# Hybrid transformer block: windowed attention, bidirectional retention, gated feed-forward, in split fp32

A Trainium2 kernel in Tile, and a series of changes to it. Each change is traced through the code, then its result is given.

Each fp32 operand of the large products is split into a float32r high part and a remainder, and `passes` adds three PE matmuls per product into one PSUM bank. Weight granules are loaded by DMA into `raw`, split into `wh` and `wl`, and consumed in the FFN by `gate_up` and `down` and before it by `step`, which walks `seq` and is interleaved by `fill` and `need` with Python generators for retention, attention and query work. The retention states sit in `kv` tiles, the attention softmax subtracts the maximum of each row's window and sink, and the outputs are written back into `X_hi` and `X_lo` for the output projection and the FFN. Every tile comes from a tagged pool, whose slots and semaphores Tile manages. The wrappers around the four engines ask for program order up to the start of the FFN, after which the scheduler is free.

## The inputs

The reference program's inputs, by name, type and shape:

~~~text
x: float32 [1, 1024, 1024]
attn_norm_w: float32 [1, 1024]
w_in: float32 [1, 1024, 2816]
q_norm_w: float32 [1, 64]
k_norm_w: float32 [1, 64]
attn_sink: float32 [1, 8]
ret_log_decay_fwd: float32 [1, 8]
ret_log_decay_bwd: float32 [1, 8]
ret_norm_w: float32 [1, 512]
w_out: float32 [1, 1024, 1024]
ffn_norm_w: float32 [1, 1024]
w_gate: float32 [1, 1024, 2816]
w_up: float32 [1, 1024, 2816]
w_down: float32 [1, 2816, 1024]
~~~

## The kernel

This version passes the check below.

~~~python
from contextlib import ExitStack
import numpy as np
import concourse.bass as bass
import concourse.tile as tile
from concourse import mybir
from concourse._compat import with_exitstack
F32 = mybir.dt.float32
F32R = mybir.dt.float32r
AF = mybir.ActivationFunctionType
ALU = mybir.AluOpType
AX = mybir.AxisListType
PSUM = bass.MemoryType.PSUM
P = 128
S = 1024
DM = 1024
NT = S // P
HD = 64
NF = 22
EPS = 1e-6
NEG = -1e30
W_BUFS = 10
RAW_BUFS = 4
MM_BUFS = 3
AX_BUFS = 5
FILL_A = 5
WIDE = 2
SLOTS = {"kr": 8, "kv": 4, "y": 8, "t1": 2, "t2": 2, "t3": 2, "t4": 2, "t5": 2, "t6": 2, "t7": 3, "t8": 3, "t9": 2}
@with_exitstack
def hymba_block(ctx, tc, x, xT, cst, prm, retw, ffnw, wqkv, wkv, wout, wg, wu, wd, out):
    nc = tc.nc
    pinned = [False]
    class Engine:
        def __init__(self, eng):
            self.eng = eng
        def __getattr__(self, name):
            fn = getattr(self.eng, name)
            def issue(*args, **kw):
                ins = fn(*args, **kw)
                if pinned[0]:
                    tc.keep_in_program_order(ins)
                return ins
            return issue
    pe, act, dve, pool = (Engine(e) for e in (nc.tensor, nc.scalar, nc.vector, nc.gpsimd))
    const = ctx.enter_context(tc.tile_pool(name="const", bufs=1))
    wp = ctx.enter_context(tc.tile_pool(name="wp", bufs=1))
    up = ctx.enter_context(tc.tile_pool(name="up", bufs=1))
    st = ctx.enter_context(tc.tile_pool(name="st", bufs=3))
    pp = ctx.enter_context(tc.tile_pool(name="pp", bufs=1, space=PSUM))
    def f32(ap):
        return ap.bitcast(F32)
    def U(name, tag, dt=F32):
        return up.tile([P, 512], dt, name=name, tag=tag, bufs=SLOTS[tag])
    def mm_ps(name):
        return pp.tile([P, 512], F32, name=name, tag="mm", bufs=MM_BUFS)
    def ax_ps(name):
        return pp.tile([P, 512], F32, name=name, tag="ax", bufs=AX_BUFS)
    def bc(ap, pos, n):
        v = ap.unsqueeze(pos)
        shape = list(v.shape)
        shape[pos] = n
        return v.broadcast_to(shape)
    ident = const.tile([P, P], F32, name="ident")
    cosT = const.tile([P, NT, HD], F32, name="cosT")
    sinT = const.tile([P, NT, HD], F32, name="sinT")
    mask = const.tile([P, 3 * P], F32, name="mask")
    idx = const.tile([P, 4], F32, name="idx")
    anw = const.tile([P, 8], F32, name="anw")
    prmt = const.tile([P, 280], F32, name="prmt")
    retw_dm = const.tile([P, DM], F32, name="retw_dm", tag="c4")
    retw_t = retw_dm[:, 0:512]
    mhalf = const.tile([P, 8], F32, name="mhalf")
    rstd = const.tile([P, 8], F32, name="rstd")
    rstd8 = const.tile([P, 8], F32, name="rstd8")
    r2 = const.tile([P, 8], F32, name="r2")
    ssq = const.tile([P, 8], F32, name="ssq")
    ld = const.tile([P, 2, 8], F32, name="ld")
    xi = const.tile([P, 8, 2], F32, name="xi")
    ze = const.tile([P, 2, 8], F32, name="ze")
    gall = const.tile([P, 2, 8], F32, name="gall")
    gt = const.tile([P, 2, 4], F32, name="gt")
    X_hi = const.tile([P, NT, 8, P], F32R, name="X_hi")
    X_lo = const.tile([P, NT, 8, P], F32R, name="X_lo")
    nc.sync.dma_start(anw[:], cst[:, 1796:1804])
    A, B, C, D, O = "a", "b", "c", "d", "o"
    src = {(A, 0): wqkv[0], (B, 0): wqkv[1], (A, 1): wqkv[2], (B, 1): wqkv[3], (C, 0): wkv, (D, 0): wqkv[4],
           (O, 0): wout[0], (O, 1): wout[1]}
    chunks = list(src)
    granules, first_granule = [], {}
    for c in chunks:
        first_granule[c] = len(granules)
        granules += [src[c][i] for i in range(src[c].shape[0])]
    ffn_first = len(granules)
    for f in range(NF):
        granules += [w[f, i] for w in (wg, wu) for i in range(2)]
        if f % 2:
            granules += [wd[f - 1 + i // 2, i % 2] for i in range(4)]
    seq = []
    for c in chunks:
        n = WIDE if seq else 3
        seq += [(c, t, k) for k in range(8) for t in range(n)] + [(c, t, k) for t in range(n, NT) for k in range(8)]
    W = []
    pos = [0]
    freed = [0]
    hold = [False]
    begun = [0]
    taken = [0]
    banks, done, blocked = {}, set(), set()
    def load_next():
        i = len(W)
        raw = wp.tile([P, 512], F32, name=f"raw{i}", tag="raw", bufs=RAW_BUFS)
        hi = wp.tile([P, 512], F32R, name=f"wh{i}", tag="wh", bufs=W_BUFS)
        lo = wp.tile([P, 512], F32R, name=f"wl{i}", tag="wl", bufs=W_BUFS)
        nc.sync.dma_start(raw[:], granules[i])
        if i < 8 and i % 2:
            dve.tensor_copy(hi[:], raw[:])
            dve.tensor_tensor(lo[:], raw[:], f32(hi[:]), op=ALU.subtract)
        elif 8 <= i < ffn_first and not hold[0]:
            act.copy(hi[:], raw[:])
            pool.tensor_tensor(lo[:], raw[:], f32(hi[:]), op=ALU.subtract)
        else:
            pool.tensor_scalar(hi[:], raw[:], 1.0, 1.0, op0=ALU.mult, op1=ALU.mult)
            pool.tensor_tensor(lo[:], raw[:], f32(hi[:]), op=ALU.subtract)
        W.append((hi, lo))
    def pump(n):
        while n and len(W) < min(len(granules), freed[0] + W_BUFS):
            load_next()
            n -= 1
    def passes(ps, lh, ll, rh, rl, first, last):
        pe.matmul(ps, lh, rh, start=first, stop=False)
        pe.matmul(ps, lh, rl, start=False, stop=False)
        pe.matmul(ps, ll, rh, start=False, stop=last)
    def step():
        c, t, k = seq[pos[0]]
        pos[0] += 1
        per = 2 if c[0] == C else 1
        g = first_granule[c] + k // per
        while len(W) <= g:
            load_next()
        if c == chunks[0] and t == 0:
            split_x(k, 0)
        if k == 0:
            banks[c, t] = mm_ps(f"{c[0]}{c[1]}_{t}")
            begun[0] += 1
        width = 512 // per
        o = (k % per) * width
        hi, lo = W[g]
        passes(banks[c, t][:, :width], X_hi[:, t, k, :], X_lo[:, t, k, :], hi[:, o:o + width], lo[:, o:o + width],
               k == 0, k == 7)
        if c == chunks[0] and t == 3:
            split_x(k, 1)
        if k == 7:
            done.add((c, t))
        if t == NT - 1 and (k + 1) % per == 0:
            freed[0] = g + 1
        if not hold[0] and pos[0] % 2 == 0:
            pump(1)
    def can_step():
        if pos[0] >= len(seq):
            return False
        c, t, k = seq[pos[0]]
        if (c[0], t, k // 4) in blocked:
            return False
        return k > 0 or begun[0] - taken[0] < MM_BUFS
    def fill(n):
        while n and can_step():
            step()
            n -= 1
    def need(c, t):
        while (c, t) not in done:
            step()
        return banks[c, t]
    def took():
        taken[0] += 1
    xs = up.tile([P, 8, 512], F32, name="xs", tag="b16", bufs=1)
    xcount = [0]
    def split_x(k, half):
        xv = xs[:, xcount[0] % 8, :]
        xcount[0] += 1
        nc.sync.dma_start(xv, xT[k][:, half * 512:half * 512 + 512])
        xv = xv.rearrange("p (t c) -> p t c", c=P)
        xh = X_hi[:, half * 4:half * 4 + 4, k, :]
        xl = X_lo[:, half * 4:half * 4 + 4, k, :]
        act.activation(xh, xv, AF.Copy, scale=anw[:, k:k + 1])
        dve.scalar_tensor_tensor(xl, xv, anw[:, k:k + 1], f32(xh), op0=ALU.mult, op1=ALU.subtract)
    def row_rms(t):
        i = xcount[0] % 8
        xcount[0] += 2
        xv = xs[:, i:i + 2, :]
        nc.sync.dma_start(xv, x[t * P:(t + 1) * P, :].rearrange("p (a c) -> p a c", a=2))
        c = slice(t, t + 1)
        act.activation(xv, xv, AF.Square, accum_out=ssq[:, c])
        dve.tensor_scalar(ssq[:, c], ssq[:, c], 1.0 / DM, EPS, op0=ALU.mult, op1=ALU.add)
        pool.tensor_tensor(rstd[:, c], ssq[:, c], mhalf[:, 0:1], op=ALU.pow)
        dve.tensor_scalar(rstd8[:, c], rstd[:, c], HD ** -0.5, None, op0=ALU.mult)
        dve.scalar_tensor_tensor(r2[:, c], rstd[:, c], 1.0 / HD, rstd[:, c], op0=ALU.mult, op1=ALU.mult)
    pinned[0] = True
    pool.memset(mhalf[:], -0.5)
    warm = const.tile([P, 1], F32, name="warm")
    def act_table(func):
        act.activation(warm[:], mhalf[:, 0:1], func)
    act_table(AF.Exp)
    hold[0] = True
    fill(24)
    hold[0] = False
    for t in range(3):
        row_rms(t)
    nc.sync.dma_start(prmt[:], prm)
    nc.sync.dma_start(idx[:], cst[:, 1792:1796])
    nc.sync.dma_start(cosT[:].rearrange("p t d -> p (t d)"), cst[:, 0:512])
    nc.sync.dma_start(sinT[:].rearrange("p t d -> p (t d)"), cst[:, 512:1024])
    nc.sync.dma_start(ident[:], cst[:, 1408:1536])
    nc.sync.dma_start(retw_t, retw)
    qw, qws, kw, kws = (prmt[:, i * HD:(i + 1) * HD] for i in range(4))
    sink = prmt[:, 256:264]
    l3 = prmt[:, 264:280].rearrange("p (f h) -> p f h", f=2)
    dve.tensor_scalar(ld[:], l3, -1.0, None, op0=ALU.mult)
    dve.tensor_tensor(ld[:], ld[:], l3, op=ALU.min)
    for fb in range(2):
        dve.tensor_scalar(xi[:, :, fb], ld[:, fb, :], idx[:, fb:fb + 1], None, op0=ALU.mult)
        dve.tensor_scalar(ze[:, fb, :], ld[:, fb, :], idx[:, 2 + fb:3 + fb], None, op0=ALU.mult)
    act.activation(xi[:], xi[:], AF.Exp)
    act.activation(ze[:], ze[:], AF.Exp)
    act.activation(gall[:], ld[:], AF.Exp, scale=float(P))
    g4 = gall[:].rearrange("p f (j two) -> p f j two", two=2)
    for par in range(2):
        dve.tensor_copy(gt[par * 64:par * 64 + 64], g4[par * 64:par * 64 + 64, :, :, par])
    def rope(outv, in_v, ct, stb, nh, name, scale=None, add=True):
        t2 = U(f"{name}_t2", "t9")
        n = nh * HD
        o3 = outv.rearrange("p (h d) -> p h d", d=HD)
        a3 = in_v.rearrange("p (h d) -> p h d", d=HD)
        t3 = t2[:, :n].rearrange("p (h d) -> p h d", d=HD)
        if scale is None:
            dve.tensor_tensor(o3, a3, bc(ct, 1, nh), op=ALU.mult)
            sw = in_v.rearrange("p (h s d) -> p h s d", s=2, d=32)[:, :, ::-1, :]
            dve.tensor_tensor(t2[:, :n].rearrange("p (h s d) -> p h s d", s=2, d=32), sw,
                              bc(stb.rearrange("p (s d) -> p s d", s=2), 1, nh), op=ALU.mult)
        else:
            dve.scalar_tensor_tensor(o3, a3, scale, bc(ct, 1, nh), op0=ALU.mult, op1=ALU.mult)
            for d0, d1 in ((0, 32), (32, 0)):
                dve.scalar_tensor_tensor(t3[:, :, d0:d0 + 32], a3[:, :, d1:d1 + 32], scale,
                                         bc(stb[:, d0:d0 + 32], 1, nh), op0=ALU.mult, op1=ALU.mult)
        finish = lambda eng: eng.tensor_tensor(outv, outv, t2[:, :n], op=ALU.add)
        if add:
            finish(dve)
        return finish
    ab = const.tile([P, 2, P], F32, name="ab")
    nc.sync.dma_start(ab[:].rearrange("p a n -> p (a n)"), cst[:, 1536:1792])
    dm = retw_dm[:, 512:1024]
    def decay_matrix(g):
        dv = dm.rearrange("p (h n) -> p h n", h=4)
        for h in range(4):
            hh = 4 * g + h
            dve.tensor_scalar(dv[:, h, :], ab[:, 0, :], ld[:, 0, hh:hh + 1], None, op0=ALU.mult)
            dve.scalar_tensor_tensor(dv[:, h, :], ab[:, 1, :], ld[:, 1, hh:hh + 1], dv[:, h, :], op0=ALU.mult, op1=ALU.add)
        act.activation(dm, dm, AF.Exp)
    def kv_phase(g, t, ps, kr, rv, KV):
        n = f"a{g}{t}"
        rope(kr, ps[:, 0:256], cosT[:, t, :], sinT[:, t, :], 4, n, rstd8[:, t:t + 1])
        act.activation(rv, ps[:, 256:512], AF.Copy, scale=rstd[:, t:t + 1])
        vz = U(f"{n}vz", "t6")
        vzv = vz[:].rearrange("p (j f q e) -> p j f q e", j=2, f=2, q=2)
        v4 = rv.rearrange("p (j q e) -> p j q e", j=2, q=2)
        for fb in range(2):
            z = ze[:, fb, 4 * g:4 * g + 4].rearrange("p (j q) -> p j q", j=2)
            dve.tensor_tensor(vzv[:, :, fb], v4, bc(z, 3, HD), op=ALU.mult)
        kh, kl = U(f"{n}kh", "t3", F32R), U(f"{n}kl", "t4", F32R)
        act.activation(kh[:, :256], kr, AF.Copy)
        vh, vl = U(f"{n}vh", "t1", F32R), U(f"{n}vl", "t2", F32R)
        act.activation(vh[:], vz[:], AF.Copy)
        dve.tensor_tensor(kl[:, :256], kr, f32(kh[:, :256]), op=ALU.subtract)
        dve.tensor_tensor(vl[:], vz[:], f32(vh[:]), op=ALU.subtract)
        yield
        pk = ax_ps(f"{n}pk")
        for j in range(2):
            passes(pk[:, j * 256:j * 256 + 256], kh[:, j * P:j * P + P], kl[:, j * P:j * P + P],
                   vh[:, j * 256:j * 256 + 256], vl[:, j * 256:j * 256 + 256], True, True)
        yield
        pkv = pk[:].rearrange("p (j f q e) -> p j f q e", j=2, f=2, q=2)
        for fb in range(2):
            slot = t if fb == 0 else 7 - t
            if slot == 7:
                continue
            for par in range(2):
                rows = slice(par * 64, par * 64 + 64)
                act.copy(KV(slot)[rows, fb], pkv[rows, :, fb, par, :])
    def kv_scan(g, KV):
        gg = bc(gt[:, :, 2 * g:2 * g + 2], 3, HD)
        for s in range(1, 7):
            tmp = st.tile([P, 2, 2, HD], F32, name=f"sc{g}{s}", tag="sc", bufs=1)
            dve.tensor_tensor(tmp[:], KV(s - 1), gg, op=ALU.mult)
            dve.tensor_tensor(KV(s), KV(s), tmp[:], op=ALU.add)
    def states(g, c, KV, BD, rv, vhl):
        bR = [BD[:, 2 + c % 2, i * 512:i * 512 + 512].rearrange("p (j q f e) -> p j q f e", j=2, q=2, f=2) for i in range(2)]
        vv = vhl[:].rearrange("p (h i e) -> p h i e", h=4, i=2)
        v4 = rv.rearrange("p (h e) -> p h e", h=4)
        act.activation(vv[:, :, 0, :], v4, AF.Copy)
        for par in range(2):
            rows = slice(par * 64, par * 64 + 64)
            for fb, slot in ((0, c - 1), (1, 6 - c)):
                if slot < 0:
                    for i in range(2):
                        pool.memset(f32(bR[i][rows, :, par, fb, :]), 0.0)
                    continue
                r = KV(slot)[rows, fb]
                act.copy(bR[0][rows, :, par, fb, :], r)
                pool.tensor_tensor(bR[1][rows, :, par, fb, :], r, f32(bR[0][rows, :, par, fb, :]), op=ALU.subtract)
        pool.tensor_tensor(vv[:, :, 1, :], v4, f32(vv[:, :, 0, :]), op=ALU.subtract)
    def ret_phase(g, c, ps, kr, vhl, BD, yv):
        n = f"r{g}{c}"
        qr = U(f"{n}qr", "t1")
        rope(qr[:, :256], ps[:, 0:256], cosT[:, c, :], sinT[:, c, :], 4, n, rstd[:, c:c + 1])
        gw = qr[:, 256:512]
        act.activation(gw, ps[:, 256:512], AF.Silu, scale=rstd[:, c:c + 1])
        pool.tensor_tensor(gw, gw, retw_t[:, g * 256:g * 256 + 256], op=ALU.mult)
        yield
        pt = ax_ps(f"{n}pt")
        for j in range(2):
            pe.transpose(pt[:, 256 + j * P:256 + j * P + P], kr[:, j * P:j * P + P], ident[:])
        for j in range(2):
            pe.transpose(pt[:, j * P:j * P + P], qr[:, j * P:j * P + P], ident[:])
        qkh, qkl = U(f"{n}qkh", "t2", F32R), U(f"{n}qkl", "t3", F32R)
        act.copy(qkh[:], pt[:])
        dve.tensor_tensor(qkl[:], pt[:], f32(qkh[:]), op=ALU.subtract)
        half = lambda a, i: BD[:, a + c % 2, i * 512:i * 512 + 512]
        bq = [half(0, i).rearrange("p (j q n) -> p j q n", j=2, q=2) for i in range(2)]
        bR = [half(2, i).rearrange("p (j q f e) -> p j q f e", j=2, q=2, f=2) for i in range(2)]
        for i, qk in ((0, qkh), (1, qkl)):
            for par in range(2):
                rows = slice(par * 64, par * 64 + 64)
                act.copy(bq[i][rows, :, par, :], f32(qk[rows, 0:256]).rearrange("p (j n) -> p j n", j=2))
        yield
        psS = ax_ps(f"{n}s")
        for j in range(2):
            k0 = 256 + j * P
            f2 = lambda v: v[:, j].rearrange("p q n -> p (q n)")
            passes(psS[:, j * 256:j * 256 + 256], qkh[:, k0:k0 + P], qkl[:, k0:k0 + P], f2(bq[0]), f2(bq[1]), True, True)
        sd, sh, sl = U(f"{n}sd", "t6"), U(f"{n}sh", "t7", F32R), U(f"{n}sl", "t8", F32R)
        dve.tensor_tensor(sd[:], psS[:], dm, op=ALU.mult)
        act.copy(sh[:], sd[:])
        psC = ax_ps(f"{n}c")
        for j in range(2):
            f3 = lambda v: v[:, j].rearrange("p q f e -> p (q f e)")
            passes(psC[:, j * 256:j * 256 + 256], qkh[:, j * P:j * P + P], qkl[:, j * P:j * P + P], f3(bR[0]), f3(bR[1]),
                   True, True)
        dve.tensor_tensor(sl[:], sd[:], f32(sh[:]), op=ALU.subtract)
        cx = U(f"{n}cx", "t5")
        cv = cx[:].rearrange("p (h f e) -> p h f e", h=4, f=2)
        dve.tensor_tensor(cv, psC[:].rearrange("p (h f e) -> p h f e", h=4, f=2), bc(xi[:, 4 * g:4 * g + 4, :], 3, HD), op=ALU.mult)
        yield
        psI = ax_ps(f"{n}i")
        for h in range(4):
            o = h * P
            pe.matmul(psI[:, o:o + P], sh[:, o:o + P], vhl[:, o:o + P], start=True, stop=False)
            pe.matmul(psI[:, o:o + P], sl[:, o:o + P], vhl[:, o:o + P], start=False, stop=True)
        yield
        dve.tensor_tensor(cx[:], cx[:], psI[:], op=ALU.add)
        y4 = yv.rearrange("p (h e) -> p h e", h=4)
        dve.tensor_tensor(y4, cv[:, :, 0, :], cv[:, :, 1, :], op=ALU.add)
        sq = cx[:, 0:256]
        act.activation(sq, yv, AF.Square)
        ss = st.tile([P, 4], F32, name=f"{n}ss", tag="ss")
        rn = st.tile([P, 4], F32, name=f"{n}rn", tag="rn")
        yield
        dve.tensor_reduce(ss[:], sq.rearrange("p (h e) -> p h e", h=4), AX.X, ALU.add)
        dve.tensor_scalar(ss[:], ss[:], 1.0 / HD, EPS, op0=ALU.mult, op1=ALU.add)
        pool.tensor_tensor(rn[:], ss[:], mhalf[:, :4], op=ALU.pow)
        yield
        dve.tensor_tensor(y4, y4, bc(rn[:], 2, HD), op=ALU.mult)
        pool.tensor_tensor(yv, yv, gw, op=ALU.mult)
    def drain(gen):
        for _ in gen:
            pass
    def go(gen):
        next(gen, None)
    Y = [None] * NT
    BD = None
    old = iter(())
    for g in range(2):
        kvt = [U(f"KV{g}{i}", "kv") for i in range(4)]
        KV = lambda s: kvt[s // 2][:].rearrange("p (s f j e) -> p s f j e", s=2, f=2, j=2)[:, s % 2]
        krv = [U(f"krv{g}{t}", "kr") for t in range(NT)]
        prev = iter(())
        for t in range(NT):
            ps = need((A, g), t)
            gen = kv_phase(g, t, ps, krv[t][:, 0:256], krv[t][:, 256:512], KV)
            go(gen)
            took()
            if g == 0 and t + 3 < NT:
                row_rms(t + 3)
            go(old)
            drain(prev)
            fill(FILL_A)
            go(gen)
            drain(old)
            if t == 2:
                decay_matrix(g)
                act_table(AF.Silu)
            if g == 0 and t >= 4:
                if t == 4:
                    BD = up.tile([P, 4, DM], F32R, name="BD", tag="b16", bufs=1)
                pool.memset(f32(BD[:, t - 4, :]), 0.0)
            prev = gen
        drain(prev)
        fill(3)
        kv_scan(g, KV)
        vhl = U(f"vhl{g}0", "t4", F32R)
        states(g, 0, KV, BD, krv[0][:, 256:512], vhl)
        for c in range(NT):
            ps = need((B, g), c)
            if g == 0:
                Y[c] = U(f"Y{c}", "y")
            gen = ret_phase(g, c, ps, krv[c][:, 0:256], vhl, BD, Y[c][:, g * 256:g * 256 + 256])
            go(gen)
            took()
            go(old)
            fill(2)
            go(gen)
            drain(old)
            fill(3)
            go(gen)
            if c + 1 < NT:
                vhl = U(f"vhl{g}{c + 1}", "t4", F32R)
                states(g, c + 1, KV, BD, krv[c + 1][:, 256:512], vhl)
            fill(2)
            go(gen)
            fill(1)
            go(gen)
            old = gen
    nc.sync.dma_start(mask[:], cst[:, 1024:1408])
    ffnw_t = const.tile([P, DM], F32, name="ffnw_t", tag="c4")
    nc.sync.dma_start(ffnw_t[:], ffnw)
    K = up.tile([P, 4, S], F32R, name="K", tag="b16", bufs=1)
    V = [U(f"V{i}", "kv", F32R) for i in range(4)]
    vview = lambda t: V[t // 2][:].rearrange("p (t g i e) -> p t g i e", t=2, g=2, i=2)[:, t % 2]
    nsink = const.tile([P, 8], F32, name="nsink")
    def key_value(t, ps):
        n = f"k{t}"
        k32 = U(f"{n}k", "t1")
        sq = k32[:, 256:384]
        act.activation(sq, ps[:, 0:P], AF.Square)
        pv = ps[:, P:256].rearrange("p (g e) -> p g e", g=2)
        vv = vview(t)
        act.activation(vv[:, :, 0, :], pv, AF.Copy, scale=rstd[:, t:t + 1])
        a = st.tile([P, 8], F32, name=f"{n}a", tag="hsa")
        b = st.tile([P, 8], F32, name=f"{n}b", tag="hsb")
        kn = k32[:, P:256]
        dve.tensor_tensor(kn.rearrange("p (g d) -> p g d", g=2), ps[:, 0:P].rearrange("p (g d) -> p g d", g=2),
                          bc(kw, 1, 2), op=ALU.mult)
        dve.tensor_reduce(a[:, :2], sq.rearrange("p (h d) -> p h d", d=HD), AX.X, ALU.add)
        dve.tensor_scalar(a[:, :2], a[:, :2], r2[:, t:t + 1], EPS, op0=ALU.mult, op1=ALU.add)
        pool.tensor_tensor(b[:, :2], a[:, :2], mhalf[:, :2], op=ALU.pow)
        dve.scalar_tensor_tensor(vv[:, :, 1, :], pv, rstd[:, t:t + 1], f32(vv[:, :, 0, :]), op0=ALU.mult, op1=ALU.subtract)
        rope(k32[:, :P], kn, cosT[:, t, :], sinT[:, t, :], 2, n)
        kk = k32[:, 0:P].rearrange("p (g d) -> p g d", g=2)
        dve.scalar_tensor_tensor(kk, kk, rstd[:, t:t + 1], bc(b[:, :2], 2, HD), op0=ALU.mult, op1=ALU.mult)
        ks = U(f"{n}ks", "t2")
        ksv = ks[:].rearrange("p (g i r d) -> p g i r d", g=2, i=2, r=2)
        for g in range(2):
            act.activation(ksv[:, g, 0].bitcast(F32R), bc(kk[:, g], 1, 2), AF.Copy)
        yield
        for g in range(2):
            dve.tensor_tensor(ksv[:, g, 1], bc(kk[:, g], 1, 2), ksv[:, g, 0], op=ALU.subtract)
        pt = ax_ps(f"{n}pt")
        for i in range(4):
            pe.transpose(pt[:, i * P:i * P + P], ks[:, i * P:i * P + P], ident[:])
        act.copy(K[:, :, t * P:t * P + P], pt[:].rearrange("p (a n) -> p a n", a=4))
    def query(t, out):
        n = f"q{t}"
        ps = need((D, 0), t)
        q32 = U(f"{n}q", "t1")
        act.activation(q32[:], ps[:], AF.Square)
        yield
        a = st.tile([P, 8], F32, name=f"{n}a", tag="hsa")
        b = st.tile([P, 8], F32, name=f"{n}b", tag="hsb")
        dve.tensor_reduce(a[:], q32[:].rearrange("p (h d) -> p h d", d=HD), AX.X, ALU.add)
        dve.tensor_scalar(a[:], a[:], r2[:, t:t + 1], EPS, op0=ALU.mult, op1=ALU.add)
        add = rope(q32[:], ps[:], cosT[:, t, :], sinT[:, t, :], 8, n, add=False)
        took()
        yield
        pool.tensor_tensor(b[:], a[:], mhalf[:], op=ALU.pow)
        add(pool)
        yield
        dve.tensor_scalar(b[:], b[:], rstd8[:, t:t + 1], -1.0, op0=ALU.mult, op1=ALU.mult)
        q3 = q32[:].rearrange("p (h d) -> p h d", d=HD)
        dve.tensor_tensor(q3, q3, bc(b[:], 2, HD), op=ALU.mult)
        qs = [U(f"{n}qs{i}", ("t2", "t3")[i]) for i in range(2)]
        qv = [q[:].rearrange("p (h i d) -> p h i d", h=4, i=2) for q in qs]
        qa = [q32[:, i * 256:i * 256 + 256].rearrange("p (h d) -> p h d", h=4) for i in range(2)]
        for i in range(2):
            act.activation(qv[i][:, :, 0, :].bitcast(F32R), qa[i], AF.Copy)
        yield
        for i in range(2):
            pool.tensor_tensor(qv[i][:, :, 1, :], qa[i], qv[i][:, :, 0, :], op=ALU.subtract)
        yield
        for i in range(2):
            pt = ax_ps(f"{n}pt{i}")
            for h in range(4):
                pe.transpose(pt[:, h * P:h * P + P], qs[i][:, h * P:h * P + P], ident[:])
            qt = U(f"{n}qT{i}", ("t4", "t5")[i], F32R)
            act.copy(qt[:], pt[:])
            out.append(qt)
    def attend(t, kv, qT, yA):
        n = f"q{t}{kv}"
        b0 = max(t - 1, 0)
        nb = min(t + 1, NT - 1) - b0 + 1
        nk = nb * P
        mo = (b0 - (t - 1)) * P
        hs = slice(4 * kv, 4 * kv + 4)
        nm, es, den = (st.tile([P, 4], F32, name=f"{n}{v}", tag=v) for v in ("nm", "es", "den"))
        pr = []
        for j in range(4):
            pss = ax_ps(f"{n}s{j}")
            for i in range(2):
                pe.matmul(pss[:, :nk], qT[kv][:, j * P:j * P + P], K[:, 2 * kv + i, b0 * P:b0 * P + nk],
                          start=i == 0, stop=i == 1)
            sm = U(f"{n}sm{j}", "kr")
            dve.tensor_tensor_reduce(sm[:, :nk], pss[:, :nk], mask[:, mo:mo + nk], 1.0, 3.0e38, ALU.add, ALU.min,
                                     accum_out=nm[:, j:j + 1])
            pr.append(sm)
        dve.tensor_tensor(nm[:], nm[:], nsink[:, hs], op=ALU.min)
        dve.tensor_tensor(es[:], nm[:], sink[:, hs], op=ALU.add)
        yield
        for j in range(4):
            act.activation(pr[j][:, :nk], pr[j][:, :nk], AF.Exp, bias=nm[:, j:j + 1], scale=-1.0,
                           accum_out=den[:, j:j + 1])
            if j == 0:
                act.activation(es[:], es[:], AF.Exp)
        yield
        dve.tensor_tensor(den[:], den[:], es[:], op=ALU.add)
        dve.reciprocal(den[:], den[:])
        for j in range(4):
            pool.tensor_scalar(pr[j][:, :nk], pr[j][:, :nk], den[:, j:j + 1], 1.0, op0=ALU.mult, op1=ALU.mult)
        yield
        fill(1)
        po = ax_ps(f"{n}o")
        ph, pl = [], []
        for b in range(nb):
            pt = ax_ps(f"{n}p{b}")
            for j in range(4):
                pe.transpose(pt[:, j * P:j * P + P], pr[j][:, b * P:b * P + P], ident[:])
            ph.append(U(f"{n}ph{b}", "t7", F32R))
            pl.append(U(f"{n}pl{b}", "t8", F32R))
            act.copy(ph[b][:], pt[:])
            dve.tensor_tensor(pl[b][:], pt[:], f32(ph[b][:]), op=ALU.subtract)
        fill(1)
        for b in range(nb):
            vv = vview(b0 + b)[:, kv].rearrange("p i e -> p (i e)")
            pe.matmul(po[:], vv, ph[b][:], start=b == 0, stop=False)
            pe.matmul(po[:], vv, pl[b][:], start=False, stop=b == nb - 1)
            if b:
                fill(1)
        yield
        own = slice(kv * HD, kv * HD + HD)
        other = slice(HD - kv * HD, P - kv * HD)
        act.copy(yA[own, :], po[other, :])
        dve.tensor_tensor(yA[own, :], yA[own, :], po[own, :], op=ALU.add)
        if kv:
            yh = X_hi[:, t, 0:4, :].rearrange("p j n -> p (j n)")
            yl = X_lo[:, t, 0:4, :].rearrange("p j n -> p (j n)")
            act.activation(yh, yA[:], AF.Copy)
            pool.tensor_tensor(yl, yA[:], f32(yh), op=ALU.subtract)
            blocked.discard((O, t, 0))
    def ret_rows(t):
        pt = ax_ps(f"py{t}")
        for j in range(4):
            pe.transpose(pt[:, j * P:j * P + P], Y[t][:, j * P:j * P + P], ident[:])
        yh = X_hi[:, t, 4:8, :].rearrange("p j n -> p (j n)")
        yl = X_lo[:, t, 4:8, :].rearrange("p j n -> p (j n)")
        act.copy(yh, pt[:])
        dve.tensor_tensor(yl, pt[:], f32(yh), op=ALU.subtract)
        blocked.discard((O, t, 1))
    blocked.update((O, t, i) for t in range(NT) for i in range(2))
    prev = iter(())
    for t in range(NT):
        ps = need((C, 0), t)
        gen = key_value(t, ps)
        if t == 0:
            dve.tensor_scalar(nsink[:], sink, -1.0, None, op0=ALU.mult)
        go(gen)
        took()
        drain(old)
        fill(5)
        drain(prev)
        fill(3)
        prev = gen
    act_table(AF.Exp)
    qTs = [[] for _ in range(NT)]
    queries = [query(t, qTs[t]) for t in range(NT)]
    pool.tensor_tensor(cosT[:], cosT[:], bc(qw, 1, NT), op=ALU.mult)
    pool.tensor_tensor(sinT[:], sinT[:], bc(qws, 1, NT), op=ALU.mult)
    for t in range(2):
        for _ in range(5):
            go(queries[t])
        fill(4)
        if t == 0:
            drain(prev)
    hold[0] = True
    yAs = {}
    def group(i):
        if i >= 2 * NT:
            return iter(())
        t, kv = divmod(i, 2)
        if kv == 0:
            yAs[t] = U(f"q{t}yA", "t6")
        return attend(t, kv, qTs[t], yAs[t])
    go(queries[0])
    cur = group(0)
    for _ in range(3):
        go(cur)
        fill(2)
    go(queries[1])
    go(queries[2])
    old = iter(())
    for i in range(2 * NT):
        t, kv = divmod(i, 2)
        q = queries[t + 2] if t + 2 < NT else iter(())
        nxt = group(i + 1)
        go(nxt)
        drain(old)
        go(cur)
        go(nxt)
        if kv == 0 and 0 < t and t + 1 < NT:
            go(queries[t + 1])
        go(q)
        go(nxt)
        go(q)
        if kv == 1 and t + 3 < NT:
            go(queries[t + 3])
        if i >= 8:
            ret_rows(i - 8)
        pump(1)
        old, cur = cur, nxt
    drain(old)
    hold[0] = False
    act_table(AF.Silu)
    H = [[None, None] for _ in range(NT)]
    hss = const.tile([P, NT, 2], F32, name="hss")
    hr = const.tile([P, NT], F32, name="hr")
    def residual(t, ch):
        cs = slice(ch * 512, ch * 512 + 512)
        xr = U(f"xr{t}_{ch}", "t4")
        nc.sync.dma_start(xr[:], x[t * P:(t + 1) * P, cs])
        ps = need((O, ch), t)
        h = U(f"h{t}_{ch}", ("kr", "y")[ch])
        H[t][ch] = h
        dve.tensor_tensor(h[:], ps[:], xr[:], op=ALU.add)
        took()
        sq = U(f"hsq{t}_{ch}", "t9")
        act.activation(sq[:], h[:], AF.Square, accum_out=hss[:, t, ch:ch + 1])
    def norm_rows(t):
        dve.tensor_tensor(hr[:, t:t + 1], hss[:, t, 0:1], hss[:, t, 1:2], op=ALU.add)
        dve.tensor_scalar(hr[:, t:t + 1], hr[:, t:t + 1], 1.0 / DM, EPS, op0=ALU.mult, op1=ALU.add)
        pool.tensor_tensor(hr[:, t:t + 1], hr[:, t:t + 1], mhalf[:, 0:1], op=ALU.pow)
        hn = [U(f"hn{t}_{a}", ("t1", "t2")[a]) for a in range(2)]
        for a in range(2):
            dve.scalar_tensor_tensor(hn[a][:], H[t][a][:], hr[:, t:t + 1], ffnw_t[:, a * 512:a * 512 + 512],
                                     op0=ALU.mult, op1=ALU.mult)
        yield
        for a in range(2):
            pt = ax_ps(f"pm{t}_{a}")
            for j in range(4):
                pe.transpose(pt[:, j * P:j * P + P], hn[a][:, j * P:j * P + P], ident[:])
            mh = X_hi[:, t, 4 * a:4 * a + 4, :].rearrange("p j n -> p (j n)")
            ml = X_lo[:, t, 4 * a:4 * a + 4, :].rearrange("p j n -> p (j n)")
            act.copy(mh, pt[:])
            dve.tensor_tensor(ml, pt[:], f32(mh), op=ALU.subtract)
    for t in range(NT):
        residual(t, 0)
        fill(8)
    prev = iter(())
    for t in range(NT):
        residual(t, 1)
        gen = norm_rows(t)
        go(gen)
        fill(4)
        drain(prev)
        fill(4)
        prev = gen
    AT = {}
    wpos = [ffn_first]
    def weights(n):
        i = wpos[0]
        wpos[0] += n
        freed[0] = i
        while len(W) < i + n:
            load_next()
        return W[i:i + n]
    def gate_up(f):
        w4 = weights(4)
        for half in range(2):
            ts4 = slice(4 * half, 4 * half + 4)
            pg = mm_ps(f"pg{f}{half}")
            pu = mm_ps(f"pu{f}{half}")
            for ps, w in ((pg, w4[0:2]), (pu, w4[2:4])):
                for k in range(8):
                    wh, wl = w[k // 4]
                    c = slice((k % 4) * P, (k % 4) * P + P)
                    passes(ps[:], wh[:, c], wl[:, c], X_hi[:, ts4, k, :], X_lo[:, ts4, k, :], k == 0, k == 7)
                if f == 0 and half == 0 and ps is pg:
                    drain(prev)
                    pinned[0] = False
            a = U(f"sg{f}{half}", "kv")
            act.activation(a[:], pg[:], AF.Silu)
            dve.tensor_tensor(a[:], a[:], pu[:], op=ALU.mult)
            tg = 4 * (f % 2) + 2 * half + 1
            ah, al = U(f"ah{f}{half}", f"t{tg}", F32R), U(f"al{f}{half}", f"t{tg + 1}", F32R)
            act.activation(ah[:], a[:], AF.Copy)
            dve.tensor_tensor(al[:], a[:], f32(ah[:]), op=ALU.subtract)
            AT[f, half] = ah, al
    def down(f0, w4, last):
        for t in range(NT):
            for ch in range(2):
                ps = ax_ps(f"pd{f0}{t}{ch}")
                for i in range(2):
                    ah, al = AT[f0 + i, t // 4]
                    c = slice((t % 4) * P, (t % 4) * P + P)
                    wh, wl = w4[2 * i + ch]
                    passes(ps[:], ah[:, c], al[:, c], wh[:], wl[:], i == 0, i == 1)
                h = H[t][ch]
                dve.tensor_tensor(h[:], h[:], ps[:], op=ALU.add)
                if last:
                    nc.sync.dma_start(out[t * P:(t + 1) * P, ch * 512:ch * 512 + 512], h[:])
    for f in range(0, NF, 2):
        gate_up(f)
        gate_up(f + 1)
        down(f, weights(4), f + 2 == NF)
_NAMES = ["x", "xT", "cst", "prm", "retw", "ffnw", "wqkv", "wkv", "wout", "wg", "wu", "wd"]
def _constants():
    pos = np.arange(S, dtype=np.float32)
    inv = np.float32(10000.0) ** (-np.arange(0, HD, 2, dtype=np.float32) / np.float32(HD))
    ang = (pos[:, None] * inv[None, :]).astype(np.float32)
    c, s = np.cos(ang), np.sin(ang)
    cos = np.concatenate([c, c], -1).reshape(NT, P, HD).transpose(1, 0, 2).reshape(P, -1)
    sin = np.concatenate([-s, s], -1).reshape(NT, P, HD).transpose(1, 0, 2).reshape(P, -1)
    i = np.arange(P, dtype=np.float32)
    d = i[None, :] - i[:, None]
    mask = np.concatenate([np.where(d >= 0, 0.0, -NEG), np.zeros((P, P)), np.where(d <= 0, 0.0, -NEG)], 1)
    idx = np.stack([i + 1, P - i, P - 1 - i, i], 1)
    return [cos, sin, mask, np.eye(P), np.maximum(d, 0), np.maximum(-d, 0), idx]
def _layout(v):
    f = np.float32
    ktiles = lambda w: w.reshape(8, P, -1)
    w_in = v["w_in"][0]
    cols = lambda a, n: w_in[:, a:a + n]
    rq, rk, rv, rg = 768, 1280, 1792, 2304
    chunks = []
    for g in range(2):
        o = g * 256
        chunks.append(np.concatenate([cols(rk + o, 256), cols(rv + o, 256)], 1))
        chunks.append(np.concatenate([cols(rq + o, 256), cols(rg + o, 256)], 1))
    chunks.append(cols(0, 512))
    wqkv = np.stack([ktiles(c) for c in chunks])
    wkv = cols(512, 256).reshape(4, 2, P, 256).transpose(0, 2, 1, 3).reshape(4, P, 512)
    wo = v["w_out"][0]
    att = wo[:512].reshape(2, 4, HD, DM).transpose(1, 0, 2, 3).reshape(512, DM)
    wo = np.concatenate([att, wo[512:]], 0)
    wout = np.stack([ktiles(wo[:, c * 512:c * 512 + 512]) for c in range(2)])
    ftile = lambda w: w.reshape(2, 4, P, NF, P).transpose(3, 0, 2, 1, 4).reshape(NF, 2, P, 512)
    swap = lambda w: np.concatenate([w[32:], w[:32]])
    qw, kw = v["q_norm_w"][0], v["k_norm_w"][0]
    rows = lambda a: np.broadcast_to(a[None, :], (P, a.shape[0]))
    prm = rows(np.concatenate([qw, swap(qw), kw, swap(kw), v["attn_sink"][0], v["ret_log_decay_fwd"][0],
                               v["ret_log_decay_bwd"][0]]))
    cst = np.concatenate([a.astype(f) for a in _constants()] + [v["attn_norm_w"][0].reshape(8, P).T], 1)
    return {"x": v["x"][0], "xT": v["x"][0].T.reshape(8, P, S), "cst": cst, "prm": prm,
            "retw": rows(v["ret_norm_w"][0]), "ffnw": rows(v["ffn_norm_w"][0]), "wqkv": wqkv, "wkv": wkv, "wout": wout,
            "wg": ftile(v["w_gate"][0]), "wu": ftile(v["w_up"][0]), "wd": v["w_down"][0].reshape(NF, P, 2, 512).transpose(0, 2, 1, 3)}
def kernel(**inputs):
    import concourse.bacc as _bacc
    from concourse.bass_utils import run_bass_kernel_spmd as _run
    laid = _layout({k: np.asarray(a) for k, a in inputs.items()})
    nc = _bacc.Bacc("TRN2", target_bir_lowering=False, num_devices=1, dynamic_dma_scratch_size=1024)
    arrays, args = {}, []
    for name in _NAMES:
        a = np.ascontiguousarray(laid[name])
        arrays[f"in_{name}_dram"] = a
        args.append(nc.dram_tensor(f"in_{name}_dram", a.shape, mybir.dt.from_np(a.dtype), kind="ExternalInput").ap())
    args.append(nc.dram_tensor("out_0_dram", (S, DM), F32, kind="ExternalOutput").ap())
    with tile.TileContext(nc) as tc:
        hymba_block(tc, *args)
    r = _run(nc, [arrays], core_ids=[0])
    return r.results[0]["out_0_dram"].reshape(1, S, DM)
~~~

## The check

Each version is built for the chip and then run in the instruction-level simulator with its race detector on. The run must end, and the outputs must be finite and agree with the reference within bounds. A version can fail by a data race (a PSUM bank conflict among them), a semaphore race, a deadlock, NaN or inf, wrong values, a read of memory that it has not written, or a refusal by the build. The simulator fills memory that was never written with NaN and refuses most reads of bytes that still belong to an earlier tile. Tile gives a tile its slot at its first write; tiles of one tag take their slots in the order in which the code first writes them, while other ready work may be reordered; a deadlock over slots is found when the kernel is built.

## Change 1, to the kernel above

~~~diff
--- before.py
+++ after.py
@@ -193,7 +193,6 @@
         pool.tensor_tensor(rstd[:, c], ssq[:, c], mhalf[:, 0:1], op=ALU.pow)
         dve.tensor_scalar(rstd8[:, c], rstd[:, c], HD ** -0.5, None, op0=ALU.mult)
         dve.scalar_tensor_tensor(r2[:, c], rstd[:, c], 1.0 / HD, rstd[:, c], op0=ALU.mult, op1=ALU.mult)
-    pinned[0] = True
     pool.memset(mhalf[:], -0.5)
     warm = const.tile([P, 1], F32, name="warm")
     def act_table(func):
~~~

The change deletes `pinned[0] = True`, so `issue` never calls `tc.keep_in_program_order` and the scheduler is free to order instructions throughout the kernel. Two things are to be checked: whether the tags in `SLOTS`, `mm`, `ax`, `raw`, `wh` and `wl` can always be granted slots without a cycle of waits, and whether accumulation groups sharing a PSUM bank, as in `psS`, stay in sequence under Tile's tracked dependencies.

Slots come from a free pool, and tiles of one tag are first written in code order. Counting tiles still unread in code order, `kr` peaks at 8 of 8 (four `sm` of the next group beside four of the current one), `t7` and `t8` at 3 of 3, `kv` at 4 of 4, `y` at 8 of 8, `t1` to `t6` and `t9` at no more than 2 of 2 (`t4` when `states` writes the next `vhl`). The one-slot tags `b16` and `c4` change tile only after the earlier tile's last access. `ax` holds `po` plus one tile, 2 of 5. `begun[0] - taken[0] < MM_BUFS` bounds `mm` in `fill`, `need` begins at most two banks with all earlier ones taken, `gate_up` holds two, `freed[0] + W_BUFS` bounds `wh` and `wl`, and `raw` is read by the next two instructions. So the earliest pending instruction has its inputs, no later tile holds its slot, and one is free. No circle can form.

The two `passes` calls of `psS` share one 2 KiB bank. The Trainium skill, in "PSUM — Partial Sum Buffer", says a starting matmul clears the written-bits of the whole bank on the 32-partition quadrants it writes. Tile keeps the matmuls into one bank of a tile in traced order, so the three matmuls on columns 0:256 precede the start on 256:512.

Verdict: it passes the check.

Result: the version passed the check.

## Change 2, to the kernel above

~~~diff
--- before.py
+++ after.py
@@ -374,12 +374,13 @@
     def go(gen):
         next(gen, None)
     Y = [None] * NT
-    BD = None
     old = iter(())
     for g in range(2):
         kvt = [U(f"KV{g}{i}", "kv") for i in range(4)]
-        KV = lambda s: kvt[s // 2][:].rearrange("p (s f j e) -> p s f j e", s=2, f=2, j=2)[:, s % 2]
+        KV = lambda s: kvt[s // 2][:].rearrange("p (s j f e) -> p s j f e", s=2, f=2, j=2)[:, s % 2]
         krv = [U(f"krv{g}{t}", "kr") for t in range(NT)]
+        pool.memset(KV(0)[:, :, 0, :], 0.0)
+        pool.memset(KV(NT - 1)[:, :, 1, :], 0.0)
         prev = iter(())
         for t in range(NT):
             ps = need((A, g), t)
~~~

The change renames the split axes of the `KV` view from `f j` to `j f`, drops `BD = None`, and adds two `pool.memset` calls on `KV(0)` and `KV(NT - 1)` per group. Two things are to be checked: whether `kv_phase`, `kv_scan` and `states` agree on the element each `KV` index addresses, and whether the memsets take free `kv` slots and leave no zero over a needed state.

The string becomes `"p (s j f e) -> p s j f e"`: both sides are renamed alike and both axes have size 2, so the memory order stays and the axes still serve as f, j, e. `kv_phase` writes `KV(slot)[rows, fb]` from `pkv[rows, :, fb, par, :]`, both shaped j, e. `kv_scan` multiplies by `gg`, shaped f, j, e, and `states` reads `KV(slot)[rows, fb]`. All use the one lambda, so an index names the same element everywhere. `BD` is assigned at `t == 4` of group 0, before `states` receives it.

A group has four `kvt` tiles for four `kv` slots. Group 1's memsets come after the `states` call for chunk 7 of group 0, the last reader of that group's tiles, so slots fall free. The first memset zeroes j = 0 of slot 0 for both f. `kv_phase` then writes slot 0 whole, fb = 0 at t = 0 and fb = 1 at t = 7, and Tile orders the overlapping writes. Slot 7 is skipped by `if slot == 7`; `kv_scan` stops at 6 and `states` reads c - 1 and 6 - c. No zero survives into a state that is read.

Verdict: it passes the check.

Result: the version passed the check.

## Change 3, to the kernel above

~~~diff
--- before.py
+++ after.py
@@ -323,18 +323,14 @@
         act.copy(qkh[:], pt[:])
         dve.tensor_tensor(qkl[:], pt[:], f32(qkh[:]), op=ALU.subtract)
         half = lambda a, i: BD[:, a + c % 2, i * 512:i * 512 + 512]
-        bq = [half(0, i).rearrange("p (j q n) -> p j q n", j=2, q=2) for i in range(2)]
         bR = [half(2, i).rearrange("p (j q f e) -> p j q f e", j=2, q=2, f=2) for i in range(2)]
-        for i, qk in ((0, qkh), (1, qkl)):
-            for par in range(2):
-                rows = slice(par * 64, par * 64 + 64)
-                act.copy(bq[i][rows, :, par, :], f32(qk[rows, 0:256]).rearrange("p (j n) -> p j n", j=2))
         yield
         psS = ax_ps(f"{n}s")
-        for j in range(2):
-            k0 = 256 + j * P
-            f2 = lambda v: v[:, j].rearrange("p q n -> p (q n)")
-            passes(psS[:, j * 256:j * 256 + 256], qkh[:, k0:k0 + P], qkl[:, k0:k0 + P], f2(bq[0]), f2(bq[1]), True, True)
+        for h in range(4):
+            rows = slice(h % 2 * HD, h % 2 * HD + HD)
+            q0 = h // 2 * P
+            passes(psS[:, h * P:h * P + P], qkh[rows, 256 + q0:256 + q0 + P], qkl[rows, 256 + q0:256 + q0 + P],
+                   qkh[rows, q0:q0 + P], qkl[rows, q0:q0 + P], True, True)
         sd, sh, sl = U(f"{n}sd", "t6"), U(f"{n}sh", "t7", F32R), U(f"{n}sl", "t8", F32R)
         dve.tensor_tensor(sd[:], psS[:], dm, op=ALU.mult)
         act.copy(sh[:], sd[:])
~~~

The change drops the block-diagonal copies `bq` and computes `psS` per head, contracting 64 partitions of `qkh` and `qkl` directly. Two things are to be checked: whether each head's `rows` and `q0` pair the same query and key values as the block-diagonal product, and whether the four `start=True` groups, issued from partitions 0 and 64, write the one `psS` bank without overlapping in time.

In the removed product, column `j * 256` + q * 128 + n of `psS` came from rows q * 64 to q * 64 + 63 of `bq`; its other half was zero. In the new loop h = 2j + q, `rows` starts at `h % 2 * HD`, `q0 = h // 2 * P`, and the keys lie at `256 + q0`. Column `h * P` therefore receives the same key and query products, and the pairing is right.

`psS` is 512 fp32 per partition, exactly one 2 KiB bank, and all twelve matmuls write its 128 partitions. Head 0 ends with the pass whose stationary operand is `qkl` at partition 0. The next PE instruction is head 1's first pass, with `qkh` at partition 64. They sit in different row tiles, and between the two `passes` calls nothing makes PE wait for the earlier write. The Trainium skill, in "TensorE: Matmul & The Clock Gate", has such matmuls running concurrently, about 4 ns apart, while 128 columns stream for over 50 ns. Head 1 writes the bank while head 0 still does: an unordered pair of writes.

Verdict: it fails with a data race.

Result: the version failed with a data race.

~~~text
PsumBankConflict: PSUM bank conflict (core 0): PE WRITE(r00s_875) and the earlier PE WRITE(r00s_875) both use PSUM bank 5, partitions 0-31, and nothing orders them: the earlier instruction is PE instruction #307 and engine PE is only synchronized with PE instructions through #295. PSUM collision: two Tensor Engine matmuls from different row tiles (stationary operands at SBUF partitions 0 and 64, tiling mode 64x128) write the same PSUM bank quadrant (partitions 0-127 and 0-127) without ordering. The PE array runs different row tiles of one tiling mode concurrently; on trn2 this is NRT error 1004 (PSUM_COLLISION) at 4 or more fp32 columns per matmul and silently wrong sums at 1-2 columns. Order the two with a semaphore wait, or put them on different banks. (neuron-cc's scheduler fences such pairs, in a pass concourse does not run; Tile serializes the accesses to each PSUM bank.)
[cut]
~~~

## Change 4, to the kernel above

~~~diff
--- before.py
+++ after.py
@@ -23,7 +23,9 @@
 MM_BUFS = 3
 AX_BUFS = 5
 FILL_A = 5
-WIDE = 2
+AHEAD = 0
+AHEAD_W = 0
+WIDE = 1
 SLOTS = {"kr": 8, "kv": 4, "y": 8, "t1": 2, "t2": 2, "t3": 2, "t4": 2, "t5": 2, "t6": 2, "t7": 3, "t8": 3, "t9": 2}
 @with_exitstack
 def hymba_block(ctx, tc, x, xT, cst, prm, retw, ffnw, wqkv, wkv, wout, wg, wu, wd, out):
@@ -323,18 +325,14 @@
         act.copy(qkh[:], pt[:])
         dve.tensor_tensor(qkl[:], pt[:], f32(qkh[:]), op=ALU.subtract)
         half = lambda a, i: BD[:, a + c % 2, i * 512:i * 512 + 512]
-        bq = [half(0, i).rearrange("p (j q n) -> p j q n", j=2, q=2) for i in range(2)]
         bR = [half(2, i).rearrange("p (j q f e) -> p j q f e", j=2, q=2, f=2) for i in range(2)]
-        for i, qk in ((0, qkh), (1, qkl)):
-            for par in range(2):
-                rows = slice(par * 64, par * 64 + 64)
-                act.copy(bq[i][rows, :, par, :], f32(qk[rows, 0:256]).rearrange("p (j n) -> p j n", j=2))
         yield
         psS = ax_ps(f"{n}s")
-        for j in range(2):
-            k0 = 256 + j * P
-            f2 = lambda v: v[:, j].rearrange("p q n -> p (q n)")
-            passes(psS[:, j * 256:j * 256 + 256], qkh[:, k0:k0 + P], qkl[:, k0:k0 + P], f2(bq[0]), f2(bq[1]), True, True)
+        for h in range(4):
+            rows = slice(h % 2 * HD, h % 2 * HD + HD)
+            q0 = h // 2 * P
+            passes(psS[:, h * P:h * P + P], qkh[rows, 256 + q0:256 + q0 + P], qkl[rows, 256 + q0:256 + q0 + P],
+                   qkh[rows, q0:q0 + P], qkl[rows, q0:q0 + P], True, True)
         sd, sh, sl = U(f"{n}sd", "t6"), U(f"{n}sh", "t7", F32R), U(f"{n}sl", "t8", F32R)
         dve.tensor_tensor(sd[:], psS[:], dm, op=ALU.mult)
         act.copy(sh[:], sd[:])
~~~

The change sets `WIDE` to 1, adds the unread constants `AHEAD` and `AHEAD_W`, and replaces the `bq` product with per-head 64-partition matmuls into `psS`. Two things are to be checked: whether matmuls from partitions 0 and 64 never write the `psS` bank at the same time, and whether the new `seq` order lets `load_next` and `step` obtain `wh`, `wl` and `mm` slots in program order.

The loop `for h in range(4)` takes `rows` from partition 0 for h = 0 and 2, and from partition 64 for h = 1 and 3. Each head issues three matmuls with 64 contraction rows into `psS[:, h * P:h * P + P]`. The four slices, 4 * 128 fp32, fill one 2 KiB bank, and each write covers all 128 partitions. Head 0's last pass and head 1's first are neighbours in PE's queue, in row tiles at 0 and 64, with no wait between them; `keep_in_program_order` concerns only the order of issue. The Trainium skill, in "PSUM — Partial Sum Buffer", states that different row tiles cannot access one bank at the same time and that software must synchronize them. Here nothing does, so the two writes to `psS` race on the first head pair.

The `seq` order is harmless. With `WIDE = 1` a chunk after the first begins one bank at a time, `fill` keeps `begun[0] - taken[0]` within 3, and a chunk's granules, at most 8, fit the 10 `wh` and `wl` slots. The race in `psS` decides.

Verdict: it fails with a data race.

Result: the version failed with a data race.

~~~text
PsumBankConflict: PSUM bank conflict (core 0): PE WRITE(r00s_853) and the earlier PE WRITE(r00s_853) both use PSUM bank 5, partitions 0-31, and nothing orders them: the earlier instruction is PE instruction #286 and engine PE is only synchronized with PE instructions through #274. PSUM collision: two Tensor Engine matmuls from different row tiles (stationary operands at SBUF partitions 0 and 64, tiling mode 64x128) write the same PSUM bank quadrant (partitions 0-127 and 0-127) without ordering. The PE array runs different row tiles of one tiling mode concurrently; on trn2 this is NRT error 1004 (PSUM_COLLISION) at 4 or more fp32 columns per matmul and silently wrong sums at 1-2 columns. Order the two with a semaphore wait, or put them on different banks. (neuron-cc's scheduler fences such pairs, in a pass concourse does not run; Tile serializes the accesses to each PSUM bank.)
[cut]
~~~

## Change 5, to the kernel above

~~~diff
--- before.py
+++ after.py
@@ -699,7 +699,6 @@
                     passes(ps[:], wh[:, c], wl[:, c], X_hi[:, ts4, k, :], X_lo[:, ts4, k, :], k == 0, k == 7)
                 if f == 0 and half == 0 and ps is pg:
                     drain(prev)
-                    pinned[0] = False
             a = U(f"sg{f}{half}", "kv")
             act.activation(a[:], pg[:], AF.Silu)
             dve.tensor_tensor(a[:], a[:], pu[:], op=ALU.mult)
~~~

The change deletes `pinned[0] = False`, so instructions issued through the engine wrappers in `gate_up` and `down` also stay in program order. Two things are to be checked: whether each `wh` and `wl` slot that `weights` requests is released by matmuls earlier in program order, and whether the `kv`, `t1` to `t8`, `mm` and `ax` tiles of the FFN likewise wait only on earlier instructions.

Two calls of `gate_up` and one of `down` use 4 granules each, 12 per pair of f. `weights` sets `freed[0] = i` and loads no further than granule i + 3. All granules before i have had their matmuls emitted by then, because each call uses its four before the next request. Before the FFN `pump` stopped at `freed[0] + W_BUFS`, with `freed[0]` ending at `ffn_first`, so at most 10 of 10 slots are held. A new `hi` or `lo` waits for its slot on earlier instructions only.

`a` is read by the two instructions that make `ah` and `al`, so it needs 1 of 4 `kv` slots. `tg` selects `t1` to `t4` for even f and `t5` to `t8` for odd f: one tile per tag per pair, read by the `down` that closes the pair, against 2 or 3 slots. The last `hn` tiles in `t1` and `t2` are read by `drain(prev)`, before the first `ah`. `pg` and `pu` take 2 of 3 `mm`, both read before the next half, and `down` holds 1 of 5 `ax`. Every wait points backwards, so program order has no circle.

Verdict: it passes the check.

Result: the version passed the check.

## Change 6, on top of change 1

~~~diff
--- before.py
+++ after.py
@@ -23,22 +23,24 @@
 MM_BUFS = 3
 AX_BUFS = 5
 FILL_A = 5
-WIDE = 2
+AHEAD = 0
+AHEAD_W = 0
+WIDE = 1
 SLOTS = {"kr": 8, "kv": 4, "y": 8, "t1": 2, "t2": 2, "t3": 2, "t4": 2, "t5": 2, "t6": 2, "t7": 3, "t8": 3, "t9": 2}
 @with_exitstack
 def hymba_block(ctx, tc, x, xT, cst, prm, retw, ffnw, wqkv, wkv, wout, wg, wu, wd, out):
     nc = tc.nc
-    pinned = [False]
+    ahead = [AHEAD]
     class Engine:
         def __init__(self, eng):
             self.eng = eng
         def __getattr__(self, name):
             fn = getattr(self.eng, name)
             def issue(*args, **kw):
-                ins = fn(*args, **kw)
-                if pinned[0]:
-                    tc.keep_in_program_order(ins)
-                return ins
+                if not ahead[0]:
+                    return fn(*args, **kw)
+                with tc.high_priority(ahead[0]):
+                    return fn(*args, **kw)
             return issue
     pe, act, dve, pool = (Engine(e) for e in (nc.tensor, nc.scalar, nc.vector, nc.gpsimd))
     const = ctx.enter_context(tc.tile_pool(name="const", bufs=1))
@@ -106,6 +108,7 @@
     taken = [0]
     banks, done, blocked = {}, set(), set()
     def load_next():
+        was, ahead[0] = ahead[0], AHEAD_W
         i = len(W)
         raw = wp.tile([P, 512], F32, name=f"raw{i}", tag="raw", bufs=RAW_BUFS)
         hi = wp.tile([P, 512], F32R, name=f"wh{i}", tag="wh", bufs=W_BUFS)
@@ -121,6 +124,7 @@
             pool.tensor_scalar(hi[:], raw[:], 1.0, 1.0, op0=ALU.mult, op1=ALU.mult)
             pool.tensor_tensor(lo[:], raw[:], f32(hi[:]), op=ALU.subtract)
         W.append((hi, lo))
+        ahead[0] = was
     def pump(n):
         while n and len(W) < min(len(granules), freed[0] + W_BUFS):
             load_next()
@@ -698,7 +702,6 @@
                     passes(ps[:], wh[:, c], wl[:, c], X_hi[:, ts4, k, :], X_lo[:, ts4, k, :], k == 0, k == 7)
                 if f == 0 and half == 0 and ps is pg:
                     drain(prev)
-                    pinned[0] = False
             a = U(f"sg{f}{half}", "kv")
             act.activation(a[:], pg[:], AF.Silu)
             dve.tensor_tensor(a[:], a[:], pu[:], op=ALU.mult)
@@ -720,6 +723,7 @@
                 dve.tensor_tensor(h[:], h[:], ps[:], op=ALU.add)
                 if last:
                     nc.sync.dma_start(out[t * P:(t + 1) * P, ch * 512:ch * 512 + 512], h[:])
+    ahead[0] = 0
     for f in range(0, NF, 2):
         gate_up(f)
         gate_up(f + 1)
~~~

The change replaces the `pinned` mechanism with an `ahead` priority whose constants `AHEAD` and `AHEAD_W` are 0, and sets `WIDE` to 1. Two things are to be checked: whether `issue` and `load_next` keep `ahead[0]` consistent with no reference to `pinned` left, and whether the new `seq` order lets `wh`, `wl` and `mm` slots be released before the tiles that reuse them need them.

`ahead` starts as `[AHEAD]`, which holds 0. `was, ahead[0] = ahead[0], AHEAD_W` evaluates its right side first, so `was` is 0, and it is written back after `W.append((hi, lo))`. The assignment before the FFN loop is 0 as well. `issue` thus always takes `return fn(*args, **kw)` and never enters `tc.high_priority`. The version it starts from names `pinned` in the list, the `if` and one line of `gate_up`; all three go.

With `WIDE = 1` every chunk after the first finishes tile t before t + 1. `freed[0]` counts granules whose matmuls for tile 7 are emitted. `step` needs at most granule `freed[0] + 7` and `pump` stops below `freed[0] + W_BUFS`, so a load's tenth predecessor has been consumed earlier in code. `fill` begins a bank only while `begun[0] - taken[0] < MM_BUFS`, `need` begins only its own once the earlier ones are taken, and `took()` follows the bank's last reader. Slots of a tag go out in code order, so the earliest pending instruction always finds one.

Verdict: it passes the check.

Result: the version passed the check.
